# A change to a kernel

A Trainium2 kernel in raw Bass. Each change is traced through the code before it is run; then its result is given, and at the end why.

## The inputs

From the reference program:

~~~python
D_MODEL = 1024
BATCH = 1
SEQ = 1024
DEPTH = 1
D_MIX = D_MODEL
POOL_WIDTH = D_MIX // 4
POOL_WINDOWS = (2, 4, 8, 16)
N_POOL_GROUPS = len(POOL_WINDOWS)
POOL_GROUP_DIM = POOL_WIDTH // N_POOL_GROUPS
SSD_WIDTH = D_MIX - POOL_WIDTH
SSD_HEAD_DIM = 64
SSD_HEADS = SSD_WIDTH // SSD_HEAD_DIM
SSD_GROUPS = 4
SSD_HEADS_PER_GROUP = SSD_HEADS // SSD_GROUPS
SSD_STATE = 128
SSD_CONV = 4
SSD_CHUNK = 128
SSD_CONV_DIM = SSD_WIDTH + 2 * SSD_GROUPS * SSD_STATE
IN_PROJ_DIM = POOL_WIDTH + SSD_WIDTH + SSD_CONV_DIM + SSD_HEADS
N_EXPERT_GROUPS = 4
EXPERTS_PER_GROUP = 8
N_EXPERTS = N_EXPERT_GROUPS * EXPERTS_PER_GROUP
TOP_K = 2
EXPERT_FF = 512
MOE_BLOCK = 128
NORM_EPS = 1e-6
N_MIXERS = 4
HEAD_DIM = 64
N_Q_HEADS = D_MODEL // HEAD_DIM
N_KV_HEADS = 4
GQA_GROUP = N_Q_HEADS // N_KV_HEADS
ATTN_Q_DIM = N_Q_HEADS * HEAD_DIM
ATTN_KV_DIM = N_KV_HEADS * HEAD_DIM
ATTN_IN_DIM = ATTN_Q_DIM + 2 * ATTN_KV_DIM
SWA_WINDOW = 128
SWA_BLOCK = 128
MOBA_BLOCK = 256
def setup_inputs(seed=0):
    out = dict(first_inputs(seed))
    for name, value in second_inputs(seed + 1).items():
        if name != "x":
            out[name + "_2"] = value
    return out
def setup_inputs(seed=0):
    import zlib
    import numpy as np
    out = dict(_drawn_inputs(seed))
    spreads = {}
    factors = {'b_group': 6.06,
     'b_router': 4.984,
     'norm_mix_2': 5.799,
     'norm_ffn_2': 4.076,
     'swa_sinks_2': 31.464}
    for name, (base, spread) in spreads.items():
        noise = np.random.default_rng([zlib.crc32(name.encode()), seed]).standard_normal(out[name].shape)
        drawn = base * np.exp(spread * noise) if base else spread * noise
        out[name] = __import__('jax').numpy.asarray(drawn.astype(out[name].dtype))
    for name, factor in factors.items():
        out[name] = (out[name] * factor).astype(out[name].dtype)
    return out
~~~

## The kernel

This version passes the check below. Parts that the changes do not touch are left out, as marked.

~~~python
from contextlib import ExitStack, contextmanager
import concourse.bass as bass
from concourse import mybir
import numpy as np
ALU = mybir.AluOpType
ACT = mybir.ActivationFunctionType
AX = mybir.AxisListType
F32 = mybir.dt.float32
F32R = mybir.dt.float32r
I32 = mybir.dt.int32
P = 128
T = 1024
D = 1024
KT = D // P
NT = T // P
HALF = 512
POOL_T, SSD_T, CONV_T = 2, 6, 14
CONV = 4
HEADS, HD, GROUPS, STATE = 12, 64, 4, 128
HPG = HEADS // GROUPS
CH = 128
NCH = T // CH
EG, EPG = 4, 8
NE = EG * EPG
# ... lines 25 to 30 stand in the diff
NPAIR, RING = UT // 2, 17
FW, YW = FF // CT, D // CT
Q_HEADS, KV_HEADS = 16, 4
FFT = 2816 // P
# ... lines 35 to 44 left out
for _n, _w in (("b_ada", 48), ("conv_w", CONV_T * CONV), ("conv_b", CONV_T), ("d_skip", SSD_T),
               ("pool_scale", POOL_T), ("ssd_norm_w", SSD_T), ("final_norm_w", KT), ("norm_mix", KT),
               ("norm_ffn", KT), ("final_norm", KT), ("router_b", EG + NE), ("sinks", Q_HEADS),
               ("dt_bias", 1), ("a_log", 1)):
    COLS[_n] = slice(_at, _at + _w)
    _at += _w
NCOLS = _at
# ... lines 52 to 58 stand in the diff
class Lane:
    def __init__(self, stage, key):
        self.stage, self.key = stage, key
        self.sem = stage.sem("n_" + key)
# ... lines 63 to 69 left out
    def __call__(self, ins, name=None):
        ins.then_inc(self.sem, 1)
        self.count += 1
        if name:
            self.stage.marks[self.stage.name, self.key, name] = (self.count, self.per, self.trips if self.i is not None else 0)
# ... lines 75 to 78 left out
    def loop(self, trips):
        key = (self.stage.name, self.key, "loop", self.loops)
# ... lines 81 to 91 left out
class Stage:
# ... lines 93 to 103 left out
    def sb(self, name, shape, dt=F32):
        return self.ctx.enter_context(self.nc.sbuf_tensor(f"{self.name}_{name}", shape, dt))
    def ps(self, name, shape, dt=F32):
        return self.ctx.enter_context(self.nc.psum_tensor(f"{self.name}_{name}", shape, dt))
# ... lines 108 to 112 left out
    def wait(self, eng, lane, name, i=None):
        count, per, trips = self.counts.get((self.name, lane.key, name), (CREDIT + 1, 0, 0))
        if trips and i is None:
            i = trips - 1
        eng.wait_ge(lane.sem, count + per * i if trips and per else count)
# ... lines 118 to 128 left out
    def wait(self, e, name, step):
        e.wait_ge(self.sem[name], step + (self.lead + 1))
class Gemm:
    def __init__(self, st, kt=KT, psum=True):
        self.st = st
# ... lines 134 to 143 left out
    def load(self, sp, i, base, b, src, kt=KT):
        sp.wait_ge(self.s_split, 2 * i + (base + b + 1))
        sp.dma_start(self.raw[:, b, 0:kt * P], src).then_inc(self.s_loaded[b], 16)
    def split(self, pool, i, base, b, kt=KT):
# ... lines 148 to 153 left out
        pool.tensor_tensor(lo, raw, hi.bitcast(F32), ALU.subtract).then_inc(self.s_split, 1)
    def first(self, sp=None, by=None, srcs=()):
        for b in range(2):
            if sp:
                sp.dma_start(self.raw[:, b, :], srcs[b]).then_inc(self.s_loaded[b], 16)
            if by:
# ... lines 160 to 165 left out
                by.tensor_tensor(self.lo[:, b, :], self.raw[:, b, :], self.hi[:, b, :].bitcast(F32), ALU.subtract).then_inc(self.s_split, 1)
# ... lines 167 to 169 left out
    def mult(self, pe, i, base, b, xh, xl, kt=KT, hs=(0, HALF), before=None, to=None):
# ... lines 171 to 189 left out
class Kernel:
    def __init__(self, nc, ins, out, counts, marks):
        self.nc, self.ins, self.out, self.counts, self.marks = nc, ins, out, counts, marks
    def warm(self, e, bank, n):
        for _ in range(n):
            m = e.matmul(bank[:, 0:3 * P], self.const("ident"), self.consts[:, 0:3 * P], start=True, stop=True)
        return m
# ... lines 197 to 201 left out
    def build(self, upto=None):
        nc = self.nc
        with ExitStack() as ctx:
            sb = lambda n, s, d=F32: ctx.enter_context(nc.sbuf_tensor(n, s, d))
            self.cols = sb("cols", [P, NCOLS])
            self.consts = sb("consts", [P, NEARLY])
# ... lines 208 to 221 left out
            with self.stage("moew") as self.weights:
                self.raw = self.weights.sb("raw", [P, RING, 2 * D])
                self.xg, self.idx = self.weights.sb("xg", [P, D]), self.weights.sb("idx", [P, 1], I32)
                self.s_w = [self.weights.sem(f"w{p}") for p in range(UT // 2)]
# ... lines 226 to 236 left out
    def const(self, name, rows=P):
        at = CONSTS[name]
        if at.start >= NEARLY:
            return self.late[0:rows, at.start - NEARLY:at.stop - NEARLY]
        return self.consts[0:rows, at]
    def rstd(self, st, sq_sum, total, rstd, name="rstd", after=None):
        def pe(e):
            after(e)
            for h in range(0, T, HALF):
                m = e.matmul(total[:, h:h + HALF], self.const("ones"), sq_sum[:, h:h + HALF], start=True, stop=True)
            st.pe(m, name + "_sum")
# ... lines 248 to 290 left out
    def sum_squares(self, st, sq, acc, ready, each=lambda e, k: None):
# ... lines 292 to 307 left out
    def modulation(self, st, wa, silu_c, s_wa, first, trips, per=3):
        s_ada = st.sem("ada")
        def load(e, i):
            for k in range(per):
                e.wait_ge(s_ada, per * i + (k + 1))
                e.dma_start(wa[k], self.ins["w_ada"][per * i + (first + k)]).then_inc(s_wa[k], 16)
        def dve(e, i):
            for k in range(per):
                e.wait_ge(s_wa[k], 16 * i + 16)
                e.scalar_tensor_tensor(wa[k], wa[k], 1.0, silu_c[:, :], ALU.mult, ALU.mult,
                                       accum_out=self.mod[:, bass.ds(per * i + (first + k), 1)]).then_inc(s_ada, 1)
# ... lines 319 to 327 left out
    def mixer_in(self):
# ... lines 329 to 331 left out
        PAD, NB, WA = 16, 4, 5
# ... lines 333 to 336 left out
        order = [t for k in range(KT) for t in (KT + k, k)] + [2 * KT, 2 * KT + 1, 46, 47]
        with self.stage("in") as st:
# ... lines 339 to 360 left out
            turned = {("raw", t): (turn, mixes)[(t + t // NB) % 2] for t in range(NT)}
            spread = {q: (turn, mixes)[q] for q in range(2)}
# ... lines 363 to 367 left out
            with st.block() as blk:
                @blk.sync
                def _(e):
                    def tokens(t):
                        e.dma_start(xtok[:, t, :], ins["x"][t]).then_inc(s_x[t], 16)
                    def ada(n):
                        if n >= WA:
                            e.wait_ge(s_first_ada, n - WA + 1)
                        e.dma_start(first_wa[:, n % WA, :], ins["w_ada"][order[n]]).then_inc(s_first_wa[n % WA], 16)
# ... lines 377 to 381 left out
                    e.dma_start(self.consts[:, :], ins["consts"][:, 0:NEARLY]).then_inc(s_cols, 16)
# ... lines 383 to 424 left out
                def _(e):
# ... lines 426 to 469 left out
                    ident = self.consts[0:HEADS, 0:HEADS]
                    for src, at in ((0, 0), (1, HALF)):
                        st.wait(e, st.dve, "dt" if src == 0 else "dta")
# ... lines 473 to 499 left out
                def _(e):
# ... lines 501 to 517 left out
                    def spread_out(q):
                        st.wait(e, st.pe, f"spread{q}")
# ... lines 520 to 598 left out
                def _(e):
# ... lines 600 to 604 left out
                    ones = slice(KT, 2 * KT)
# ... lines 606 to 609 left out
                    def ada(n):
                        e.wait_ge(s_first_wa[n % WA], 16 * (n // WA) + 16)
                        e.scalar_tensor_tensor(first_wa[:, n % WA, :], first_wa[:, n % WA, :], 1.0, silu_c, ALU.mult, ALU.mult,
                                               accum_out=self.mod[:, order[n]:order[n] + 1]).then_inc(s_first_ada, 1)
# ... lines 614 to 621 left out
                        st.dve(e.tensor_tensor(diag[q].rearrange("p (t n) -> p t n", n=P), self.const("ident").unsqueeze(1).to_broadcast([P, NB, P]),
                                               root[:, NB * q:NB * q + NB].unsqueeze(2).to_broadcast([P, NB, P]), ALU.mult), f"diag{q}")
# ... lines 624 to 627 left out
                    def scaled(n):
                        h, k = FIRST[n]
                        st.wait(e, st.act, f"spread{h}")
# ... lines 631 to 676 left out
                    e.wait_ge(s_first_ada, len(order))
# ... lines 678 to 715 left out
                    for src, dst in ((0, self.dt_tok), (1, dta_tok)):
                        st.wait(e, st.pe, f"dt_turned{src}")
# ... lines 718 to 720 left out
                    for j in range(POOL_T):
# ... lines 722 to 734 left out
                        for half, src in ((0, s), (1, r)):
                            rows = slice(64 * half, 64 * half + 64)
# ... lines 737 to 748 left out
    def ssd(self):
# ... lines 750 to 753 left out
        with self.stage("ssd") as st:
# ... lines 755 to 765 left out
            cb, bt, idle = (st.ps(n, [P, HALF]) for n in ("cb", "bt", "idle"))
            s_fill, s_zeros, s_state0, s_skip = (st.sem(n) for n in ("fill", "zeros", "state0", "skip"))
            s_row = [st.sem(f"row{b}") for b in range(3)]
            spread = lambda e, c: e.wait_ge(s_row[c % 3], 16 * (c // 3) + 16)
# ... lines 770 to 783 left out
            with st.block() as blk:
                @blk.sync
                def _(e):
                    for c in range(NCH):
# ... lines 788 to 795 left out
                        if c == 3:
                            e.wait_ge(s_zeros, 1)
                            with e.Fori(2 * T // P, NGRP) as i:
                                e.dma_start(self.y_dram[bass.ds(i * P, P), :].rearrange("p (a d) -> p a d", a=2), zeros.unsqueeze(1).to_broadcast([P, 2, HALF])).then_inc(s_fill, 16)
# ... lines 800 to 802 left out
                    e.wait_ge(s_fill, 16 * (NGRP - 2 * T // P))
                @blk.gpsimd
                def _(e):
                    steps.start(e, "pool")
                    d_skip = self.cols[:, COLS["d_skip"]]
                    e.tensor_tensor(skip[:, :, :], self.const("ident").unsqueeze(1).to_broadcast([P, SSD_T, P]),
                                    d_skip.unsqueeze(2).to_broadcast([P, SSD_T, P]), ALU.mult).then_inc(s_skip, 1)
# ... lines 810 to 815 left out
                def _(e):
# ... lines 817 to 822 left out
                    def turn_b(c):
                        wait(e, "btok", c - 1)
                        for g in range(GROUPS):
                            k = e.transpose(bt[:, g * P:(g + 1) * P], xbc[:, B0 + g, cols(c)], self.const("ident"))
# ... lines 827 to 844 left out
                                    k = e.matmul(xy[HD * j:HD * (j + 1), at], w[:, (h + j) * HD:(h + j + 1) * HD], x[:, (h + j) * CH:(h + j + 1) * CH],
                                                 start=False, stop=last)
                        done(k, "y")
# ... lines 848 to 854 stand in the diff
                        if c + 1 < NCH:
                            decays(c + 1)
                        outputs(c)
# ... lines 858 to 868 left out
                def _(e):
                    steps.start(e, "act")
                    e.preload_act_table(ACT.Exp)
                    def exps(c):
                        b, row = c % 2, ce[c % 3]
                        spread(e, c)
# ... lines 875 to 951 left out
    def mixer_out(self):
# ... lines 953 to 955 left out
        with self.stage("mixout") as st:
# ... lines 957 to 970 left out
            with st.block() as blk:
# ... lines 972 to 989 left out
                        st.pool(e.tensor_scalar(wide[:, k, :], self.const("ones"), shift[:, k:k + 1], None, ALU.mult), "wide")
# ... lines 991 to 995 left out
                def _(e):
# ... lines 997 to 1005 left out
                    def spread(j):
                        if j:
                            st.wait(e, st.dve, f"normed1{j - 1}")
                        for q in range(2):
                            for h in range(2):
                                rows = slice(64 * h + 32 * q, 64 * h + 32 * q + 32)
# ... lines 1012 to 1072 left out
                def _(e):
# ... lines 1074 to 1076 left out
                    def split(b):
                        e.wait_ge(g.s_first, b + 1)
                        e.tensor_tensor(g.lo[:, b, :], self.w_first[:, b, :], g.hi[:, b, :].bitcast(F32), ALU.subtract).then_inc(g.s_split, 1)
# ... lines 1080 to 1088 left out
                    for n, (h, j) in enumerate(steps):
                        st.wait(e, st.pe, f"spread{j}")
# ... lines 1091 to 1107 left out
                    st.dve(e.tensor_copy(self.lg, logits[:, 0:NT * R]))
        self.keep.close()
    def tables(self, sb):
# ... lines 1111 to 1117 stand in the diff
        self.lg = self.w_route[:, :, :].rearrange("p k r -> p (k r)")
    def route(self):
        ins, nc, x = self.ins, self.nc, self.x
        R, NB = EG + NE, NGRP + 2
        with self.stage("route") as st:
            htok = lambda t: self.raw[:, 2 * NPAIR + t // 2, t % 2 * D:(t % 2 + 1) * D]
            root = st.sb("root", [P, NT])
# ... lines 1125 to 1131 stand in the diff
                n = int(np.prod(shape))
                if name not in W:
                    W[name] = st.sb(name, [P, n])
                a = W[name][:, 0:n]
                if len(shape) == 2:
                    return a.rearrange("p (a b) -> p a b", b=shape[1])
                if len(shape) == 3:
                    return a.rearrange("p (a b c) -> p a b c", b=shape[1], c=shape[2])
                return a
# ... lines 1141 to 1146 stand in the diff
                def _(e):
                    e.dma_start(self.late[:, :], ins["consts"][:, NEARLY:NCONST]).then_inc(s_late, 16)
                    for n in range(2 * NPAIR):
                        o, p = n // NPAIR, n % NPAIR
                        if o:
                            e.wait_ge(self.s_w[p], 16 * o)
                        e.dma_start(self.raw[:, n, :].rearrange("p (a d) -> p a d", a=2), self.expert_pair(o, p)).then_inc(self.s_w[p], 16)
                    e.wait_ge(s_h, 16 * NT)
                    for n in range(2 * NPAIR, RING):
                        o, p = n // NPAIR, n % NPAIR
                        e.wait_ge(self.s_w[p], 16 * o)
                        e.dma_start(self.raw[:, n, :].rearrange("p (a d) -> p a d", a=2), self.expert_pair(o, p)).then_inc(self.s_w[p], 16)
                    e.wait_ge(self.s_spill, 16 * KT)
                @blk.tensor
                def _(e):
                    st.pe.start(e)
                    for t in range(NT):
                        m = e.matmul(small[:, t:t + 1], self.acc_sq[:, t * P:(t + 1) * P], self.const("ones")[:, 0:1], start=True, stop=True)
                    st.pe(m, "sums")
                    def turn(t):
                        if t >= 2:
                            st.wait(e, st.act, f"htok{t - 2}")
                        for k in range(KT):
                            m = e.transpose(turned[t % 2][:, k * P:(k + 1) * P], x[:, k, t * P:(t + 1) * P], self.const("ident"))
                        st.pe(m, f"turned{t}")
                    for t in range(6):
                        turn(t)
                    st.wait(e, st.dve, "chosen")
                    e.matmul(ranks[:, 0:NT * NE], self.const("before"), both, start=True, stop=True)
                    m = e.matmul(ranks[:, NT * NE:2 * NT * NE], self.const("ones"), both, start=True, stop=True)
# ... lines 1177 to 1182 stand in the diff
                        m = e.matmul(small[:, NT:NT + NB], one_p[:, n, :], one_g[:, n, :], start=(n == 0), stop=(n == 2 * NT - 1))
                    st.pe(m, "rows")
                    st.wait(e, st.dve, "expert")
                    m = e.matmul(small[0:1, P:2 * P], expert, self.const("ident"), start=True, stop=True)
                    st.pe(m, "expert_row")
                @blk.scalar
                def _(e):
# ... lines 1190 to 1194 left out
                    for t in range(NT):
                        st.wait(e, st.pe, f"turned{t}")
                        st.act(e.activation(htok(t), turned[t % 2][:, :], ACT.Copy, scale=root[:, t:t + 1]), f"htok{t}")
# ... lines 1198 to 1204 left out
                def _(e):
                    st.wait(e, st.dve, "rows")
                    e.tensor_copy(self.idx[:, :], self.rows[:, 0:1]).then_inc(self.s_idx, 1)
# ... lines 1208 to 1210 left out
                    e.indirect_dma_start(out=self.xg[:, :], out_offset=None, in_=self.h_dram,
                                         in_offset=bass.IndirectOffsetOnAxis(ap=self.idx[:, 0:1], axis=0)).then_inc(self.s_g, 16)
                @blk.vector
                def _(e):
                    dve = st.dve
                    dve.start(e)
                    def do(ins, name=None):
                        dve(ins, name)
                        dve.settle()
                    def over(a, *shape):
                        return a.to_broadcast([P, *shape])
                    iota8 = self.const("iota8")
# ... lines 1223 to 1229 left out
                    PADS = NE // 2
                    run = [buf(f"run{b}", PADS + NE) for b in range(2)]
# ... lines 1232 to 1242 left out
                    do(e.tensor_tensor(g_exp, lg[:, :, 0:EG], over(g_most.unsqueeze(2), NT, EG), ALU.subtract), "g_arg")
                    el = lg[:, :, EG:].rearrange("p t (g x) -> p t g x", g=EG)
                    prod, within = buf("prod", NT, EG, EPG), buf("within", NT, EPG)
                    g_wide = over(g_one.unsqueeze(3), NT, EG, EPG)
                    do(e.tensor_tensor(prod, el, g_wide, ALU.mult))
                    do(e.tensor_reduce(within, prod.rearrange("p t g x -> p t x g"), AX.X, ALU.add))
                    one, most = [buf(f"one{k}", NT, EPG) for k in range(2)], [buf(f"most{k}", NT) for k in range(2)]
# ... lines 1250 to 1252 left out
                    do(e.tensor_tensor(e_exp, most[1], most[0], ALU.subtract), "e_arg")
                    hot = [buf(f"hot{k}", NT, EG, EPG) for k in range(2)]
                    for k in range(2):
                        do(e.tensor_tensor(hot[k], over(one[k].unsqueeze(2), NT, EG, EPG), g_wide, ALU.mult))
                    flat = [buf(f"hot{k}", NT * NE) for k in range(2)]
                    do(e.tensor_tensor(both, flat[0], flat[1], ALU.add), "chosen")
                    st.wait(e, st.pe, "ranked")
                    rank, tot = buf("rank", NT, NE), one_p[:, NT:NT + 2, :].rearrange("p a b -> p (a b)").rearrange("p (t x) -> p t x", x=NE)
                    upto, cnt = buf("prod", NT, NE), buf("cnt", NE)
                    do(e.tensor_copy(tot, ranks[:, NT * NE:2 * NT * NE].rearrange("p (t x) -> p t x", x=NE)))
                    do(e.memset(upto[:, 0, :], 0.0))
                    for t in range(1, NT):
# ... lines 1265 to 1282 stand in the diff
                        do(e.tensor_reduce(slot[:, k * NT:(k + 1) * NT], buf(f"hot{k}", NT, NE), AX.X, ALU.add))
                    in_block, blocks = buf("in_block", 2 * NT), buf("blocks", 2 * NT)
                    do(e.tensor_scalar(blocks, slot, 1.0 / P, -(P - 1) / (2.0 * P), ALU.mult, ALU.add))
                    do(e.tensor_scalar(blocks, blocks, ROUND, -ROUND, ALU.add, ALU.add))
                    do(e.scalar_tensor_tensor(in_block, blocks, -float(P), slot, ALU.mult, ALU.add))
                    do(e.tensor_tensor(one_g, over(blocks.unsqueeze(2), 2 * NT, NB), over(self.const("iota128")[:, 0:NB].unsqueeze(1), 2 * NT, NB), ALU.is_equal))
                    for k in range(2):
                        c = slice(k * NT, (k + 1) * NT)
                        do(e.tensor_tensor(one_g[:, c, :], one_g[:, c, :], over(self.const("tokid").unsqueeze(2), NT, NB), ALU.mult))
                        do(e.tensor_tensor(one_p[:, c, :], over(in_block[:, c].unsqueeze(2), NT, P), over(self.const("iota128").unsqueeze(1), NT, P), ALU.is_equal), f"one_p{k}")
                    ended = buf("ended", NE)
                    do(e.tensor_scalar(ended, end, self.const("tokid")[:, 0:1], None, ALU.is_le))
                    do(e.tensor_reduce(expert, ended, AX.X, ALU.add))
                    do(e.tensor_scalar(expert, expert, float(NE - 1), None, ALU.min), "expert")
                    do(e.tensor_copy(self.slots[:, :], slot))
                    do(e.tensor_copy(self.end_of[:, :], end))
                    begun, ng = buf("begun", NGRP), buf("ng", 1)
                    do(e.tensor_tensor(begun, over(end[:, NE - 1:NE], NGRP), self.const("group_steps"), ALU.is_gt))
                    do(e.tensor_reduce(ng, begun, AX.X, ALU.add))
# ... lines 1302 to 1304 left out
                    do(e.tensor_copy(self.rows[:, :], small[:, NT:NT + NB]), "rows")
                    do(e.tensor_copy(self.expert_of[0:1, :], small[0:1, P:P + NTAB]))
                    psum_, den = buf("g_sum", NT), buf("den", NT)
                    st.wait(e, st.act, "g_exp")
                    do(e.tensor_reduce(psum_, g_exp, AX.X, ALU.add))
                    st.wait(e, st.act, "e_exp")
                    do(e.tensor_scalar(den, e_exp, 1.0, None, ALU.add))
                    do(e.tensor_tensor(den, den, psum_, ALU.mult))
                    do(e.reciprocal(self.gates[:, 0:NT], den))
# ... lines 1314 to 1320 stand in the diff
        UP_ACT, LATE_ACT = ((2, 2),), ((), ((7, 1),))
        DOWN = {"dve": (8, 2), "act": (10, 2)}
        KC = FW // P
        with self.stage("moe") as st:
# ... lines 1325 to 1329 left out
            hu = [st.ps(f"hu{b}", [P, HALF]) for b in range(2)]
            yp = [st.ps(f"y{b}", [P, HALF]) for b in range(2)]
            xturn, aturn = st.ps("xturn", [P, D]), st.ps("aturn", [P, HALF])
            s_copied = [st.sem(f"copied{p}") for p in range(NPAIR)]
# ... lines 1334 to 1338 left out
            ngroups = lambda e: e.value_load(self.groups[0:1, 0:1], min_val=0, max_val=NGRP - 1)
            expert = lambda e, v: e.value_load(self.expert_of[0:1, bass.ds(v, 1)], min_val=0, max_val=NE - 1)
            place = lambda o, p: (NPAIR * o + p) % RING
            landed = lambda o, t, n: raw[:, bass.ds(place(o, t // 2), 1), D * (t % 2):D * (t % 2 + n)].rearrange("p a d -> p (a d)")
            flat = lambda w, t, n: w[:, t:t + n, :].rearrange("p t d -> p (t d)")
            rows = lambda j: slice(TOK * j, TOK * (j + 1))
            def copy_up(e, k, v, pieces, o, then=lambda: None):
                for n_, (t, n) in enumerate(pieces):
                    e.wait_ge(s_w[t // 2], 16 * o + 16)
                    e.wait_ge(s_upfree, KT * v + (t + n))
                    e.nop(nofuse=True)
                    to, src = flat(wup, t, n), landed(o, t, n)
# ... lines 1351 to 1354 left out
            def copy_down(e, k, v, o):
                t, n = DOWN[k]
                e.wait_ge(s_w[t // 2], 16 * o + 16)
                e.wait_ge(s_downfree, FF // P * v + (t - KT + n))
                e.nop(nofuse=True)
                to, src = flat(wdown, t - KT, n), landed(o, t, n)
                m = e.activation(to, src, ACT.Copy) if k == "act" else e.tensor_copy(to, src)
                m.then_inc(s_copied[t // 2], n)
            def copy_x(e, k, g):
# ... lines 1364 to 1366 left out
                for j in half:
                    to, src = xt[:, j, :], xturn[:, j * P:(j + 1) * P]
                    if k == "dve":
                        m = e.tensor_scalar(to, src, scale[:, j:j + 1], shift[:, j:j + 1], ALU.mult, ALU.add)
                    else:
                        m = e.activation(to, src, ACT.Identity, bias=shift[:, j:j + 1], scale=scale[:, j:j + 1])
                m.then_inc(s_xt[k], 1)
# ... lines 1374 to 1394 stand in the diff
                    e.wait_ge(s_upfree, KT * CT * n + KT * (CT + 1))
                    e.dma_start(self.x[:, :, :], self.xt_dram).then_inc(self.s_spill, 16)
                @blk.gpsimd
                def _(e):
                    n = ngroups(e)
                    def gather(g):
                        e.nop(nofuse=True)
                        e.tensor_copy(idx[:, :], self.rows[:, g:g + 1] if isinstance(g, int) else self.rows[:, bass.ds(g, 1)]).then_inc(s_idx, 1)
                        e.wait_ge(s_idx, g + 1)
                        e.nop(nofuse=True)
                        e.indirect_dma_start(out=xg[:, :], out_offset=None, in_=self.h_dram,
                                             in_offset=bass.IndirectOffsetOnAxis(ap=idx[:, 0:1], axis=0)).then_inc(s_g, 16)
# ... lines 1407 to 1411 left out
                    with e.Fori(0, NGRP - 1) as i:
# ... lines 1413 to 1471 left out
                def _(e):
# ... lines 1473 to 1482 left out
                    def send(v, u):
                        e.wait_ge(s_yout, v + 3)
                        e.dma_start(self.y_dram[bass.ds(TOK * v, TOK), :].rearrange("t (j c) -> j t c", j=CT), ysb[:, u, :]).then_inc(s_sent[u], 16)
                    def group(g, unit, first=False):
                        x = {} if first else {-1: expert(e, unit(-1))}
                        for u in range(CT):
# ... lines 1489 to 1497 left out
                            def more():
# ... lines 1499 to 1522 left out
                def _(e):
# ... lines 1524 to 1532 left out
                    def group(g, unit, first=False):
                        x = {} if first else {-1: expert(e, unit(-1))}
                        for u in range(CT):
# ... lines 1536 to 1542 left out
                            def more():
# ... lines 1544 to 1560 left out
    def middle(self):
# ... lines 1562 to 1564 left out
        HT = NT // 2
# ... lines 1566 to 1569 left out
        with self.stage("mid") as st:
# ... lines 1571 to 1574 left out
            rows = [self.acc_sq[:, :].rearrange("p (r t) -> p r t", r=2), st.sb("rows1", [P, 2, HALF])]
            weigh = st.sb("weigh", [P, KT, 2])
            small, root, fold = st.sb("small", [P, 2, 2 * HT]), st.sb("root", [P, 2, 2 * HT]), st.sb("fold", [P, KT])
            diag = st.sb("diag", [P, HT, P])
            turned = [st.ps(f"turned{b}", [P, D]) for b in range(2)]
            sums, spread = st.ps("sums", [P, HALF]), st.ps("spread", [P, HALF])
# ... lines 1581 to 1585 left out
            with st.block() as blk:
# ... lines 1587 to 1598 left out
                def _(e):
                    def gather(n):
                        if n >= HT + 2:
                            st.wait(e, st.pe, f"turned{n - 2}")
                        for k in range(2):
                            at = n + NT * k
                            e.indirect_dma_start(out=ys(k, n), out_offset=None, in_=self.y_dram,
                                                 in_offset=bass.IndirectOffsetOnAxis(ap=self.slots[:, at:at + 1], axis=0)).then_inc(s_g[n], 16)
# ... lines 1607 to 1620 left out
                def _(e):
                    st.pe.start(e)
                    e.sem_inc(g.s_mult, 2)
                    def turn(n):
# ... lines 1625 to 1627 left out
                        for k in range(KT):
                            m = e.transpose(turned[n % 2][:, k * P:(k + 1) * P], ys(0, n)[:, k * P:(k + 1) * P], self.const("ident"))
                        st.pe(m, f"turned{n}")
# ... lines 1631 to 1637 left out
                    def spread_rows(h, r):
                        st.wait(e, st.dve, f"diag{h}{r}")
                        if (h, r) == (0, 1):
                            st.wait(e, st.pe, "warm")
                        else:
                            st.wait(e, st.act, {(0, 0): "rows01", (1, 1): "rows00", (1, 0): "rows11"}[h, r])
                        for t in range(HT):
                            m = e.matmul(spread[:, t * P:(t + 1) * P], self.const("ones"), diag[:, t, :], start=True, stop=True)
# ... lines 1646 to 1656 stand in the diff
                    square_sums(1)
                    product(0, 0, lambda k: st.wait(e, st.dve, f"lo0{k}"))
                    square_sums(2)
# ... lines 1660 to 1685 left out
                def _(e):
# ... lines 1687 to 1706 left out
                    def row(h, r):
                        st.wait(e, st.pe, f"spread{h}{r}")
# ... lines 1709 to 1732 left out
                def _(e):
# ... lines 1734 to 1744 left out
                    def add(n):
                        st.wait(e, st.pe, f"turned{n}")
# ... lines 1747 to 1775 left out
                            st.dve(e.tensor_scalar(diag[:, t, :], self.const("ident"), root[:, h, at:at + 1], None, ALU.mult), f"diag{h}{r}")
                    def evict(h, j):
                        g.ready(e, j // 2, QKV * h, j % 2)
                        if j == 0:
                            st.wait(e, st.act, f"rows{h}1")
                        g.empty(e.tensor_tensor(self.qkv[:, j, half(h)], g.acc[j % 2][:, :], rows[h][:, 1, :], ALU.mult))
                    def renorm(h, k):
                        if k == 0:
                            st.wait(e, st.act, f"rows{h}0")
# ... lines 1785 to 1821 left out
    def attention(self):
        qkv, QT, G4 = self.qkv, Q_HEADS * HD // P, Q_HEADS // KV_HEADS
        K0, V0, NU, NP = QT, QT + 2, NT * KV_HEADS // 2, 6
        with self.stage("att") as st:
# ... lines 1826 to 1830 left out
            small = lambda name: st.sb(name, [P, KV_HEADS, G4])
# ... lines 1832 to 1834 left out
            tp, op = st.ps("turned", [P, 2 * HALF]), st.ps("o", [P, 2 * HALF])
# ... lines 1836 to 1851 left out
            with st.block() as blk:
                @blk.gpsimd
                def _(e):
                    start(e, "pool")
                    for u in range(NU):
                        for j, g in both(u):
                            wait(e, "rden", u)
                            wait(e, "turned", g - 2)
                            e.nop(nofuse=True)
                            done(e.tensor_tensor(heads(diag[j % 2]), self.const("ident").unsqueeze(1).to_broadcast([P, G4, P]),
                                                 rden[:, j, :].unsqueeze(2).to_broadcast([P, G4, P]), ALU.mult), "diag")
# ... lines 1863 to 1913 left out
                def _(e):
# ... lines 1915 to 1925 left out
                    def odd(u):
                        wait(e, "turned", both(u)[1][1])
# ... lines 1928 to 1938 left out
                    for u in range(NU):
# ... lines 1940 to 1945 left out
                        else:
                            wait(e, "turned", both(u)[0][1])
# ... lines 1948 to 1956 left out
                def _(e):
# ... lines 1958 to 1961 left out
                    def score(u):
                        n = u // 2
                        wait(e, "scores", u)
                        for j, g in both(u):
                            wait(e, "turned", g - NP)
# ... lines 1967 to 1994 left out
                    for u in range(NU):
# ... lines 1996 to 1999 left out
                        wait(e, "turned", both(u)[0][1])
# ... lines 2001 to 2009 left out
    def tail(self):
        x, acc_sq, ins = self.x, self.acc_sq, self.ins
        ah, al = self.xh, self.xl
        HT, LASTW = NT // 2, FF_PARTS[-1]
        with self.stage("ff") as st:
# ... lines 2015 to 2020 left out
            turned = [total, st.ps("turned", [P, D])]
# ... lines 2022 to 2034 left out
            with st.block() as blk:
                @blk.sync
                def _(e):
# ... lines 2038 to 2048 left out
                    with e.Fori(0, KT // 2) as i:
                        for b in range(2):
                            g.load(e, i, b_half, b, down[-1][2 * i + b], kt=LASTW)
# ... lines 2052 to 2066 left out
                        with e.Fori(0, KT if n == len(parts) - 1 else KT // 2) as i:
                            for b in range(2):
                                g.split(e, i, b_down, b, kt=w)
                @blk.tensor
# ... lines 2071 to 2077 stand in the diff
                    for n, w, at, b_up, b_down in parts:
                        if n == 0:
                            g.mult(e, 0, b_up, 0, yh, yl, before=lambda k: st.wait(e, st.dve, f"y_lo{k % 2}", k // 2))
# ... lines 2081 to 2091 left out
                    def token_sums(h):
                        st.wait(e, st.dve, f"sum{h}{KT - 1}")
                        for t in range(HT):
                            at = P * (HT * h + t)
                            m = e.matmul(g.acc[0][:, HALF + t:HALF + t + 1], acc_sq[:, at:at + P], self.const("ones")[:, 0:1], start=True, stop=True)
                        st.pe(m, f"token_sums{h}")
                    def turn(t):
                        h, at = t // HT, P * t
                        st.wait(e, st.act, f"z{h}{KT - 1}")
                        if t == 1:
                            st.wait(e, st.pe, "warm")
# ... lines 2103 to 2120 left out
                def _(e):
# ... lines 2122 to 2140 left out
                    def out(t):
                        st.wait(e, st.pe, f"turned{t}")
# ... lines 2143 to 2229 left out
def layout(a):
# ... lines 2231 to 2246 left out
    cols[:, COLS["d_skip"]] = per_tile(np.repeat(a["d_skip"][0], HD))
# ... lines 2248 to 2253 left out
    cols[:, COLS["router_b"]] = np.concatenate([a["b_group"][0], a["b_router"][0]])[None]
# ... lines 2255 to 2257 left out
    k = np.arange(P)
    consts = np.zeros((P, NCONST), f)
    consts[:, CONSTS["ident"]] = np.eye(P)
    consts[:, CONSTS["ones"]] = 1
    consts[:, CONSTS["upto"]] = k[:, None] <= k[None]
    consts[:, CONSTS["before"]] = k[:, None] < k[None]
    window = np.array([[2, 4], [8, 16]])[:, k // 64].T
    consts[:, CONSTS["pool_first"]] = (window[:, :, None] / np.minimum(np.arange(1, 17), window[:, :, None])).reshape(P, 32)
    consts[:, CONSTS["pool_inv"]] = 1.0 / window
    consts[:, CONSTS["iota8"]] = np.arange(8)
# ... lines 2268 to 2273 stand in the diff
    ok = (d >= 0) & (d < P)
    wpool = np.zeros((P, POOL_T, P), f)
    for g in range(4):
        wpool[64 * (g % 2):64 * (g % 2) + 64, g // 2, 64 * (g % 2):64 * (g % 2) + 64] = a["w_pool"][0, g]
    down = a["ffn_w_down_2"][0]
    at = np.cumsum((0,) + FF_PARTS) * P
    return {
        "cols": cols, "consts": consts, "member": member,
        "member_t": np.tile(np.ascontiguousarray(member.transpose(2, 1, 0)), (4, 1, 1)),
        "dist": np.stack([np.where(ok, -d, 0), np.where(ok, 0, -BIG)], 1).astype(f),
        "x": np.ascontiguousarray(a["x"][0]).reshape(NT, P, D),
        "w_ada": np.ascontiguousarray(a["w_ada"][0].T).reshape(-1, P, D),
        "c_rows": np.tile(a["c"][0].reshape(1, D), (P, 1)),
        "w_in": tiles(np.concatenate([xbc, dt, pad, u, z], axis=1)),
        "w_pool": wpool,
        "w_out": tiles(a["w_out"][0]),
        "w_route": np.ascontiguousarray(np.concatenate([a["w_group"][0], a["w_router"][0]], 1).reshape(KT, P, EG + NE).transpose(1, 0, 2)),
        "w13": np.ascontiguousarray(a["w13"][0]), "w2": np.ascontiguousarray(a["w2"][0]),
# ... lines 2292 to 2313 left out
~~~

## The check

Each version is built for the chip and then run in the instruction-level simulator with its race detector on. The run must end, and the outputs must be finite and agree with the reference within bounds. A version can fail by a data race, a semaphore race, a deadlock, NaN or inf, wrong values, a read of memory that it has not written, or a refusal by the build. The simulator fills memory that was never written with NaN and refuses most reads of bytes that still belong to an earlier tile. The race detector takes semaphore waits and drains, with what follows from them, as order. Queue order serves between TensorE's matmuls and transposes, except in the row-tile case below; on another engine it does not order a compute instruction's write after an earlier compute instruction's read, whatever the distance. It also counts as data races, when nothing orders them, two engines on one PSUM bank and 32-partition quadrant, reads included; two matmuls from different row tiles of one tiling mode into one bank and quadrant; and two Pool instructions in which different Q7 cores both read or both write the same 16 partitions, the cores being counted from each operand's start partition. A wait on an engine's compute instruction covers its earlier compute instructions. Most reads of SBUF or PSUM bytes last written under another tensor's name are refused, padding included.

## Change 1, to the kernel above

~~~diff
--- before.py
+++ after.py
@@ -25,6 +25,7 @@
 FF = 512
 TOK = 32
 CT = P // TOK
+EARLY = 3
 NGRP = -(-(2 * T // TOK + NE - 1) // CT)
 NTAB = NGRP * CT + CT
 UT = KT + FF // P
@@ -52,7 +53,8 @@
 CONSTS = {}
 _at = 0
 for _n, _w in (("ident", P), ("ones", P), ("upto", P), ("pool_first", 32), ("pool_inv", 2), ("before", P),
-               ("iota8", 8), ("iota128", P), ("group_steps", NGRP), ("tokid", NT)):
+               ("iota8", 8), ("iota128", P), ("group_steps", NGRP), ("tokid", NT),
+               ("prio", NE), ("rank_at", NE)):
     CONSTS[_n] = slice(_at, _at + _w)
     _at += _w
 NCONST, NEARLY = _at, CONSTS["before"].start
@@ -848,7 +850,7 @@
                     turn_x(0)
                     turn_b(0)
                     decays(0)
-                    self.warm(e, idle[:, :], 20)
+                    self.warm(e, idle[:, :], 8)
                     e.wait_ge(s_state0, 1)
                     e.wait_ge(s_skip, 1)
                     for c in range(NCH):
@@ -1111,7 +1113,7 @@
         self.slots = sb("slots", [P, 2 * NT], I32)
         self.gates = sb("gates", [P, 2 * NT])
         self.expert_of = sb("expert_of", [P, NTAB], I32)
-        self.end_of = sb("end_of", [P, NE], I32)
+        self.end_of, self.order = sb("end_of", [P, NE], I32), sb("order", [P, NE], I32)
         self.groups = sb("groups", [P, 1], I32)
         self.rows = sb("rows", [P, NGRP + 2], I32)
         self.w_route, self.b_route = sb("w_route", [P, KT, EG + NE]), sb("b_route", [P, EG + NE])
@@ -1125,7 +1127,7 @@
             self.late, s_late = st.sb("late", [P, NCONST - NEARLY]), st.sem("late")
             one_p = st.sb("one_p", [P, 2 * NT, P])
             turned = [st.ps(f"turned{b}", [P, D]) for b in range(2)]
-            ranks, small = st.ps("ranks", [P, HALF]), st.ps("small", [P, HALF])
+            ranks, small, queue = (st.ps(n, [P, HALF]) for n in ("ranks", "small", "queue"))
             s_h = st.sem("h")
             W = {}
             def buf(name, *shape):
@@ -1141,6 +1143,7 @@
             both, one_g = buf("both", NT * NE), buf("one_g", 2 * NT, NB)
             g_exp, e_exp = buf("g_exp", NT, EG), buf("e_exp", NT)
             expert = buf("expert", 1)
+            units_p, at_p, start_p = buf("units_p", P)[0:NE, :], buf("at_p", NE)[0:NE, :], buf("start_p", NE)[0:NE, :]
             lg = self.lg.rearrange("p (t r) -> p t r", r=R)
             with st.block() as blk:
                 @blk.sync
@@ -1177,6 +1180,13 @@
                     st.pe(m, "ranked")
                     for t in range(6, NT):
                         turn(t)
+                    st.wait(e, st.dve, "at")
+                    e.matmul(queue[:, 0:NE], units_p, at_p, start=True, stop=True)
+                    m = e.matmul(queue[0:1, NE:2 * NE], self.const("tokid", rows=NE)[:, 0:1], at_p, start=True, stop=True)
+                    st.pe(m, "queue")
+                    st.wait(e, st.dve, "start")
+                    m = e.matmul(queue[:, 2 * NE:3 * NE], self.const("ones", rows=NE), start_p, start=True, stop=True)
+                    st.pe(m, "starts")
                     for n in range(2 * NT):
                         if n % NT == 0:
                             st.wait(e, st.dve, f"one_p{n // NT}")
@@ -1265,18 +1275,33 @@
                         do(e.tensor_tensor(upto[:, t, :], upto[:, t - 1, :], tot[:, t - 1, :], ALU.add))
                     do(e.tensor_tensor(cnt, upto[:, NT - 1, :], tot[:, NT - 1, :], ALU.add))
                     do(e.tensor_tensor(rank, ranks[:, 0:NT * NE].rearrange("p (t x) -> p t x", x=NE), upto, ALU.add))
-                    nb = run[0][:, PADS:]
+                    nb, key, cut = buf("nb", NE), buf("key", NE), buf("cut", NE)[0:NE, :]
+                    ident_p = self.const("ident", rows=NE)[:, 0:NE]
+                    own, more, units, starts = (buf(n, 1)[0:NE, :] for n in ("own", "more", "units", "starts"))
+                    do(e.scalar_tensor_tensor(key, cnt, float(NE), self.const("prio"), ALU.mult, ALU.add))
+                    do(e.tensor_tensor(cut, key[0:NE, :], ident_p, ALU.mult))
+                    do(e.tensor_reduce(own, cut, AX.X, ALU.add))
+                    do(e.tensor_scalar(cut, key[0:NE, :], own, None, ALU.is_gt))
+                    do(e.tensor_reduce(more, cut, AX.X, ALU.add))
+                    do(e.tensor_scalar(at_p, self.const("rank_at", rows=NE), more, None, ALU.is_equal))
                     do(e.tensor_scalar(nb, cnt, 1.0 / TOK, (TOK - 1) / (2.0 * TOK), ALU.mult, ALU.add))
                     do(e.tensor_scalar(nb, nb, ROUND, -ROUND, ALU.add, ALU.add))
-                    blocks_of = buf("nb", NE)
-                    do(e.tensor_copy(blocks_of, nb))
+                    do(e.tensor_tensor(cut, nb[0:NE, :], ident_p, ALU.mult))
+                    do(e.tensor_reduce(units, cut, AX.X, ALU.add))
+                    do(e.tensor_scalar(units_p, self.const("ones", rows=NE), units, None, ALU.mult), "at")
+                    st.wait(e, st.pe, "queue")
+                    do(e.tensor_copy(run[0][:, PADS:], queue[:, 0:NE]))
                     for n, w in enumerate((1, 2, 4, 8, 16)):
                         a, o = run[n % 2], run[1 - n % 2]
                         do(e.tensor_tensor(o[:, PADS:], a[:, PADS:], a[:, PADS - w:PADS - w + NE], ALU.add))
                     end, start = run[1][:, PADS:], buf("start", NE)
-                    do(e.tensor_tensor(start, end, blocks_of, ALU.subtract))
-                    do(e.tensor_scalar(start, start, float(TOK), None, ALU.mult))
-                    do(e.tensor_tensor(rank, rank, over(start.unsqueeze(1), NT, NE), ALU.add))
+                    do(e.tensor_tensor(start, end, queue[:, 0:NE], ALU.subtract))
+                    do(e.tensor_tensor(cut, start[0:NE, :], at_p, ALU.mult))
+                    do(e.tensor_reduce(starts, cut, AX.X, ALU.add))
+                    do(e.tensor_scalar(start_p, ident_p, starts, float(TOK), ALU.mult, ALU.mult), "start")
+                    do(e.tensor_copy(self.order[0:1, :], queue[0:1, NE:2 * NE]))
+                    st.wait(e, st.pe, "starts")
+                    do(e.tensor_tensor(rank, rank, over(queue[:, 2 * NE:3 * NE].unsqueeze(1), NT, NE), ALU.add))
                     slot = buf("slot", 2 * NT)
                     for k in range(2):
                         do(e.tensor_tensor(flat[k], flat[k], buf("rank", NT * NE), ALU.mult))
@@ -1314,7 +1339,8 @@
                     do(e.tensor_tensor(self.gates[:, NT:], self.gates[:, 0:NT], e_exp, ALU.mult))
     def expert_pair(self, x, p):
         src, at = (self.ins["w13"], 2 * P * p) if p < KT // 2 else (self.ins["w2"], 2 * P * (p - KT // 2))
-        return src[x, at:at + 2 * P, :].rearrange("(a p) d -> p a d", p=P)
+        rows = src[x, at:at + 2 * P, :] if isinstance(x, int) else src[bass.ds(x, 1), at:at + 2 * P, :].rearrange("o r d -> (o r) d")
+        return rows.rearrange("(a p) d -> p a d", p=P)
     def experts(self):
         raw, s_w = self.raw, self.s_w
         UP_DVE = (((0, 2), (4, 2), (6, 2)), ((0, 2), (4, 2), (6, 1)))
@@ -1374,21 +1400,22 @@
             with st.block() as blk:
                 @blk.sync
                 def _(e):
-                    def load(x, p, was, gone):
+                    def load(x, p, was, gone, source):
                         e.wait_ge(s_copied[was], 2 * gone)
                         e.nop(nofuse=True)
                         e.wait_ge(s_w[p], 16 * x)
                         at = place(x, p)
                         dst = raw[:, at, :] if isinstance(at, int) else raw[:, bass.ds(at, 1), :].rearrange("p o d -> p (o d)")
-                        e.dma_start(dst.rearrange("p (a d) -> p a d", a=2), self.expert_pair(x, p)).then_inc(s_w[p], 16)
+                        e.dma_start(dst.rearrange("p (a d) -> p a d", a=2), self.expert_pair(source, p)).then_inc(s_w[p], 16)
                     def ended(x):
                         return e.value_load(self.end_of[0:1, x:x + 1] if isinstance(x, int) else self.end_of[0:1, bass.ds(x, 1)], min_val=1, max_val=NTAB)
-                    load(2, NPAIR - 1, 0, ended(0))
+                    load(2, NPAIR - 1, 0, ended(0), 2)
                     with e.Fori(0, NE - 3) as i:
                         gone = ended(i)
+                        source = e.value_load(self.order[0:1, bass.ds(i + 3, 1)], min_val=0, max_val=NE - 1)
                         for p in range(NPAIR - 1):
-                            load(i + 3, p, p + 1, gone)
-                        load(i + 3, NPAIR - 1, 0, ended(i + 1))
+                            load(i + 3, p, p + 1, gone, source)
+                        load(i + 3, NPAIR - 1, 0, ended(i + 1), source)
                     n = ngroups(e)
                     for p in range(KT // 2):
                         e.wait_ge(s_copied[p], 2 * CT * n + 2 * (CT + 1))
@@ -1646,11 +1673,11 @@
                         st.pe(m, f"spread{h}{r}")
                     def product(h, j, before=None):
                         g.mult(e, j // 2, QKV * h, j % 2, self.xh, self.xl, hs=(HALF * h,), before=before, to=0)
-                    st.pe(self.warm(e, spread[:, :], 24))
+                    st.pe(self.warm(e, spread[:, :], 11))
                     turn(0)
-                    self.warm(e, spread[:, :], 2)
+                    self.warm(e, spread[:, :], 1)
                     turn(1)
-                    st.pe(self.warm(e, spread[:, :], 2), "warm")
+                    st.pe(self.warm(e, spread[:, :], 1), "warm")
                     turn(2)
                     square_sums(0)
                     turn(3)
@@ -2071,7 +2098,7 @@
                 def _(e):
                     st.pe.start(e)
                     e.sem_inc(g.s_mult, 2)
-                    st.pe(self.warm(e, turned[1][:, 0:HALF], 6), "warm")
+                    st.pe(self.warm(e, turned[1][:, 0:HALF], 3), "warm")
                     with e.Fori(0, KT // 2) as i:
                         for b in range(2):
                             g.mult(e, i, 0, b, self.xh, self.xl)
@@ -2268,6 +2295,10 @@
     consts[:, CONSTS["iota128"]] = np.arange(P)
     consts[:, CONSTS["group_steps"]] = np.arange(NGRP) * CT
     consts[:, CONSTS["tokid"]] = k[:, None] + P * np.arange(NT)
+    e = np.arange(NE)
+    consts[:, CONSTS["prio"]] = NE - 1 - e + (e < EARLY) * (4.0 - e) * 1e5
+    place = [r if r < EARLY else EARLY + (8 * (r - EARLY) + 7) % (NE - EARLY) for r in range(NE)]
+    consts[:, CONSTS["rank_at"]] = np.argsort(place)
     group = np.arange(SSD_T * P).reshape(SSD_T, P) // (SSD_T * P // GROUPS)
     member = (group.T[:, :, None] == np.arange(32)).astype(f)
     d = P + k[:, None] - np.arange(2 * P)[None]
~~~

### Trace

1. The diff in order.
   - `EARLY = 3`.
   - `CONSTS` gains "prio" and "rank_at", 32 columns each, after "tokid", so they lie in `self.late`.
   - ssd warm-up 20 to 8 matmuls.
   - `self.order` [128, 32] I32 is new.
   - Route gains a PSUM tensor `queue` [128, 512] F32 and the views `units_p`, `at_p`, `start_p` on 32 partitions.
   - TensorE in route gains three matmuls into `queue`, two waits ("at", "start") and two marks ("queue", "starts").
   - VectorE in route ranks experts by count, reads `queue` and writes `self.order`.
   - `expert_pair` accepts a runtime index.
   - The sync loader in experts takes `source` from `self.order`.
   - Warm-ups in middle and tail shrink.
   - `layout` fills the two new constants.

2. Warm-ups: `self.warm` only repeats matmuls into one bank with `start=True, stop=True`. The counts 8, 11, 1, 1, 3 are all at least 1, so `m` is defined at each return. The marked calls keep their mark. Nothing reads a value from these matmuls. Closed.

3. Is the position table a permutation? `place[r]` is r for r = 0, 1, 2; afterwards 3 + (8(r-3)+7) % 29. Rank 3 goes to 10, rank 4 to 18, rank 31 to 3 + (231 % 29) = 3 + 28 = 31. 8 and 29 are coprime, so the 29 late places are distinct. `argsort(place)` gives the rank at each position, and `at_p[e, n] = (rank_at[n] == more[e])` is one-hot if the ranks are distinct.

4. Are the ranks distinct, and do experts 0, 1, 2 come first? `key = 32*cnt + prio`. The base part of prio, 31 - e, lies in 0..31, so ties in `cnt` break by index. An expert gets at most 1024 tokens, so a key without bonus is at most 32768 + 31. The bonuses are 4e5, 3e5, 2e5, and 3e5 + 32799 is below 4e5. All are exact integers in fp32. Ranks 0, 1, 2 are experts 0, 1, 2, which agrees with the preload in route through `self.expert_pair(o, p)` for o = 0, 1, 2 and with `load(2, NPAIR - 1, 0, ended(0), 2)`. Closed.

5. The matmul operands. `units_p` is [32, 128], `at_p` is [32, 32]: the product is [128, 32], every row holding the unit counts by position. The second takes `tokid` rows 0..31, column 0, which is e, and gives the expert at each position on partition 0. The third takes ones [32, 128] and `start_p` [32, 32] diagonal, so column e is 32 times the start of expert e. Contraction 32, starts at partition 0, fp32 out. Columns 0:32, 32:64, 64:96 are disjoint, and each is a single `start=True` matmul; the Trainium skill's PSUM page says that clears the bits, not the data, over the bank. Values survive the later starts.

6. PSUM space in route: `turned` 2 x 4 KiB is four banks, `ranks`, `small`, `queue` one each: seven of eight from the printed lines. No refusal is visible. SBUF grows by some hundreds of bytes to a couple of KiB per partition; the total cannot be formed.

7. Deadlock? TensorE order: "ranked", turns 6 and 7 (which wait on `htok4`, `htok5` from ScalarE), wait "at", two matmuls, mark "queue", wait "start", third matmul, mark "starts", then `one_p0`. VectorE order: wait "ranked", mark "at", wait "queue", mark "start", wait "starts", later `one_p0`. Each wait points to something earlier in the other queue. No cycle.

8. VectorE values. `run[0][:, PADS:]` is filled from `queue[:, 0:NE]`; five prefix passes end in `run[1]`. `start = end - queue[:, 0:NE]`. `starts[e]` is the sum over n of `start[n]*at[e, n]`. `start_p` is `ident_p * starts * TOK`. Finite and consistent; `end` by position feeds `end_of` and `expert`, and the loader uses position for slots and `source` for the weights. The offsets and lengths of `bass.ds(x, 1)` fit, with x held to 0..31. In the loop i + 3 runs 3..31, inside `order`.

9. Is every access to the `queue` bank ordered between the two engines? TensorE's first two writes come before mark "queue"; VectorE waits "queue" before `tensor_copy(run[0][:, PADS:], queue[:, 0:NE])`. Closed for those. VectorE's subtract from `queue[:, 0:NE]` comes before mark "start". TensorE then has:
   `st.wait(e, st.dve, "start")`
   `m = e.matmul(queue[:, 2 * NE:3 * NE], ...)`
   VectorE, after the instruction marked "start", has:
   `do(e.tensor_copy(self.order[0:1, :], queue[0:1, NE:2 * NE]))`
   `st.wait(e, st.pe, "starts")`
   The copy reads `queue` and stands after the mark and before the wait.

10. Does the wait for "start" cover that copy? `Lane.__call__` increments and then stores `self.count` at the named instruction: with that instruction's count at N, the mark is N. The copy raises the lane to N + 1. `Stage.wait` waits for N, so TensorE may begin the third matmul when the `start_p` write is done, the copy not yet run. `dve.settle()` in `do` belongs to VectorE's own queue and places no wait on TensorE. The wait for "starts" follows the copy, so it does not order the copy behind the matmul either. Neither direction has an edge.

11. Do they touch one bank and quadrant? `queue` has 512 fp32 columns, 2 KiB, one bank. The copy reads partition 0, columns 32..63; the matmul writes partitions 0..127, columns 64..95. Quadrant 0 is common. Different columns do not help: the Trainium skill's PSUM page states that a TensorE write and a VectorE read in the same bank and quadrant collide even at disjoint columns. The check counts exactly this as a data race.

12. Remaining places. The later `add` of `queue[:, 2*NE:3*NE]` comes after "starts". `self.order` is read as [0:1], written at [0:1], in a later stage. `self.late` was read by TensorE ("before") after "chosen"; the new reads come later still. No second fault appears.

13. Forecast: the copy of `queue` into `self.order` and the "starts" matmul into the same bank run on two engines with nothing between them, on every schedule. No build refusal or hang is visible ahead of it, and the values themselves would be right. A data race on a PSUM bank is expected as the first failure.

Verdict before the run: it fails with a data race (chance of passing: 4 in 100).

### Result

The version failed with a data race.

~~~text
PsumBankConflict: PSUM bank conflict (core 0): PE WRITE(route_queue) and the earlier DVE READ(route_queue) both use PSUM bank 6, partitions 0-31, and nothing orders them: the earlier instruction is DVE instruction #382 and engine PE is only synchronized with DVE instructions through #381.
Prior Instruction I-3875 : DVE TensorCopy wait:S[route_n_dve]>=461 out=[dt.int32@order_set:[[32, 1], [1, 32]]] in=[dt.float32@route_queue_set+32:[[512, 1], [1, 32]]]  update:S[route_n_dve]++1
Current Instruction I-3671 :  PE Matmult wait:S[route_n_dve]>=461 out=[dt.float32@route_queue_set+64:[[512, 128], [1, 32]]] in=[dt.float32@route_start_p_set:[[32, 32], [1, 32]], dt.float32@consts_set+128:[[418, 32], [1, 128]]] start_tensor_calc=True stop_tensor_calc=True tile_size=(32, 128) tile_position=(0, 0)  update:S[route_n_pe]++1
~~~

## Trying a fix

Steps 9 to 11 found this: both instructions wait for `route_n_dve` at 461, the mark "start", while the `order` copy is DVE #382 and PE is synchronized only through #381. The copy can precede that mark; its inputs have been ready since "queue".

~~~diff
--- before.py
+++ after.py
@@ -1299,6 +1299,6 @@
                     do(e.tensor_tensor(cut, start[0:NE, :], at_p, ALU.mult))
                     do(e.tensor_reduce(starts, cut, AX.X, ALU.add))
+                    do(e.tensor_copy(self.order[0:1, :], queue[0:1, NE:2 * NE]))
                     do(e.tensor_scalar(start_p, ident_p, starts, float(TOK), ALU.mult, ALU.mult), "start")
-                    do(e.tensor_copy(self.order[0:1, :], queue[0:1, NE:2 * NE]))
                     st.wait(e, st.pe, "starts")
                     do(e.tensor_tensor(rank, rank, over(queue[:, 2 * NE:3 * NE].unsqueeze(1), NT, NE), ALU.add))
~~~

The mark "start" now stands on the instruction after the copy, so the third matmul's wait covers every earlier read of `queue`, and the last read follows "starts". The swap adds no instruction, tile or wait, so counts and space stay the same, and no cycle appears. The remaining risk is a fault hidden behind this one, in the loader's runtime weight index or in left-out lines; the printed values and ranges look sound. Chance of passing: 88 in 100.

The patched version passed the check.

The run confirms that the race is gone with the values within bounds; the patched version was not run on a chip. The patch cures the fault: the wait for "start" now covers the copy. It gives up no part of the change: the "starts" matmul may not run beside the copy in any case. The copy could also stand after `st.wait(e, st.pe, "starts")`, since that wait puts the matmul before the copy and no later printed matmul writes `queue`.

## Why change 1 failed

The Trainium skill's PSUM page gives the deciding rule: two engines must be kept apart by bank and quadrant, not by address. A wait on a mark covers the marked instruction and those before it, so a bank access placed after the mark needs an edge of its own if the waiting engine then touches the same bank and quadrant. Before the change these lines needed none: neither `queue` nor the copy into `self.order` existed.

On a chip the overlap is a real hazard: the page reports error 1004 and wrong data for colliding reads, even at disjoint columns. Whether the two would meet in time is not run.

The trace in hindsight. The forecast was right, and steps 9 to 11 decided it. Step 13's "on every schedule" is right, since it speaks of the missing edge, which is there on every run; it does not say that the accesses overlap on every run, and they need not. Step 13's "the values themselves would be right" is supported by the patched version, which keeps this arithmetic. The patched version also settles the doubts on space, deadlock and the position table for the simulator. Step 10 rests on `Lane.__call__`, which is printed; the body of `settle` is left out, and the message's #381 bears the reading out.

To carry over. When an instruction that reads or writes a PSUM bank is placed after the marked instruction another engine waits on, check whether that engine then reads or writes any column of the same bank and quadrant with no other edge between the two; the wait covers the marked instruction and earlier ones only.
